# Re-pacing of background expert routing, row gathering and first fetches inside the expert-scoring blocks

A Trainium2 kernel in raw Bass, reviewed for correctness before it was run.

## The reference

~~~python
import math
import jax, jax.numpy as jnp
from jax import lax
import numpy as np
D_MODEL = 1024
BATCH = 1
SEQ = 1024
DEPTH = 1
DEC_BATCH = 1
DEC_SEQ = 32
PAST_LEN = 256
CHUNK = 64
Q_BLOCK = 128
SB_HEADS = 8
SB_HEAD_DIM = 64
SB_WIDTH = SB_HEADS * SB_HEAD_DIM
MLA_HEADS = 8
MLA_NOPE_DIM = 64
MLA_ROPE_DIM = 32
MLA_V_DIM = 64
MLA_Q_LORA = 384
MLA_KV_LORA = 256
MLA_WIDTH = MLA_HEADS * MLA_V_DIM
ROPE_THETA = 10000.0
PEER_HEADS = 8
PEER_N_KEYS = 128
PEER_N_EXPERTS = PEER_N_KEYS * PEER_N_KEYS
PEER_TOPK = 16
PEER_KEY_DIM = 256
PEER_HALF = PEER_KEY_DIM // 2
PEER_BLOCK = 128
ALPHA = (2.0 * DEPTH) ** 0.25
BETA = (8.0 * DEPTH) ** -0.25
EPS = 1e-5
NEG_INF = -1e30
IN_SIZES = (SB_WIDTH, SB_WIDTH, SB_WIDTH, MLA_Q_LORA, MLA_KV_LORA, MLA_ROPE_DIM, D_MODEL, D_MODEL)
IN_SPLITS = tuple(int(s) for s in np.cumsum(IN_SIZES)[:-1])
IN_WIDTH = int(sum(IN_SIZES))
kernel_name = "hybrid_stickbreak_mla_peer_stream_step"
def layer_norm(x, g, b):
    xf = x.astype(jnp.float32)
    mu = jnp.mean(xf, axis=-1, keepdims=True)
    var = jnp.mean(jnp.square(xf - mu), axis=-1, keepdims=True)
    return ((xf - mu) * lax.rsqrt(var + EPS) * g.astype(jnp.float32) + b.astype(jnp.float32)).astype(x.dtype)
def rms_norm(x, g):
    xf = x.astype(jnp.float32)
    ms = jnp.mean(jnp.square(xf), axis=-1, keepdims=True)
    return (xf * lax.rsqrt(ms + EPS) * g.astype(jnp.float32)).astype(x.dtype)
def rope(x, pos):
    half = x.shape[-1] // 2
    inv = ROPE_THETA ** (-jnp.arange(half, dtype=jnp.float32) / half)
    ang = pos.astype(jnp.float32)[:, None] * inv[None, :]
    shape = (ang.shape[0],) + (1,) * (x.ndim - 3) + (half,)
    cos = jnp.cos(ang).reshape(shape).astype(x.dtype)
    sin = jnp.sin(ang).reshape(shape).astype(x.dtype)
    x1, x2 = x[..., :half], x[..., half:]
    return jnp.concatenate([x1 * cos - x2 * sin, x1 * sin + x2 * cos], axis=-1)
def sweep_queries(attend, q_arrays, q_pos):
    tq = q_pos.shape[0]
    if tq <= Q_BLOCK or tq % Q_BLOCK != 0:
        return attend(*q_arrays, q_pos)
    nb = tq // Q_BLOCK
    def split(a):
        return jnp.swapaxes(a.reshape((a.shape[0], nb, Q_BLOCK) + a.shape[2:]), 0, 1)
    blocks = tuple(split(a) for a in q_arrays) + (q_pos.reshape(nb, Q_BLOCK),)
    out = lax.map(lambda args: attend(*args), blocks)
    out = jnp.swapaxes(out, 0, 1)
    return out.reshape((out.shape[0], tq) + out.shape[3:])
def stick_breaking_attend(q, k, v, q_pos, k_pos):
    z = jnp.einsum('bqhd,bkhd->bhqk', q, k, preferred_element_type=jnp.float32) * (SB_HEAD_DIM ** -0.5)
    causal = k_pos[None, :] < q_pos[:, None]
    log_beta = jax.nn.log_sigmoid(z)
    log_one_minus = jnp.where(causal, jax.nn.log_sigmoid(-z), 0.0)
    suffix = lax.cumsum(log_one_minus, axis=3, reverse=True) - log_one_minus
    a = jnp.where(causal, jnp.exp(log_beta + suffix), 0.0)
    return jnp.einsum('bhqk,bkhd->bqhd', a.astype(v.dtype), v)
def mla_attend(q_nope, q_pe, k_nope, k_pe, v, q_pos, k_pos):
    s = (jnp.einsum('bqhd,bkhd->bhqk', q_nope, k_nope, preferred_element_type=jnp.float32)
         + jnp.einsum('bqhr,bkr->bhqk', q_pe, k_pe, preferred_element_type=jnp.float32))
    s = s * ((MLA_NOPE_DIM + MLA_ROPE_DIM) ** -0.5)
    mask = (k_pos // CHUNK)[None, :] <= (q_pos // CHUNK)[:, None]
    p = jax.nn.softmax(jnp.where(mask, s, NEG_INF), axis=-1)
    return jnp.einsum('bhqk,bkhd->bqhd', p.astype(v.dtype), v)
def peer(h, peer_wq, peer_sub_keys, peer_u, peer_v):
    n = h.shape[0]
    nb = -(-n // PEER_BLOCK)
    hp = jnp.pad(h, ((0, nb * PEER_BLOCK - n), (0, 0))).reshape(nb, PEER_BLOCK, D_MODEL)
    def block(xb):
        q = (xb @ peer_wq).reshape(PEER_BLOCK, PEER_HEADS, 2, PEER_HALF)
        s = jnp.einsum('thcd,hckd->thck', q, peer_sub_keys, preferred_element_type=jnp.float32)
        s1, i1 = lax.top_k(s[:, :, 0], PEER_TOPK)
        s2, i2 = lax.top_k(s[:, :, 1], PEER_TOPK)
        cand_s = (s1[..., :, None] + s2[..., None, :]).reshape(PEER_BLOCK, PEER_HEADS, PEER_TOPK * PEER_TOPK)
        cand_i = (i1[..., :, None] * PEER_N_KEYS + i2[..., None, :]).reshape(PEER_BLOCK, PEER_HEADS, PEER_TOPK * PEER_TOPK)
        top_s, top_pos = lax.top_k(cand_s, PEER_TOPK)
        experts = jnp.take_along_axis(cand_i, top_pos, axis=-1)
        g = jax.nn.softmax(top_s, axis=-1).astype(xb.dtype)
        u = peer_u[experts]
        act = jax.nn.gelu(jnp.einsum('thkd,td->thk', u, xb), approximate=False)
        v = peer_v[experts]
        return jnp.einsum('thk,thkd->td', g * act, v)
    out = lax.map(block, hp).reshape(nb * PEER_BLOCK, D_MODEL)
    return out[:n]
def layer(x, q_pos, past, w_in, q_norm_g, w_uq, kv_norm_g, w_uk, w_uv, w_oa, w_ob, w_out,
          ln1_g, ln1_b, peer_wq, peer_sub_keys, peer_u, peer_v, ln2_g, ln2_b):
    b, t, _ = x.shape
    proj = x @ w_in
    sb_q, sb_k, sb_v, c_q, c_kv, k_r, g_a, g_b = jnp.split(proj, IN_SPLITS, axis=-1)
    sb_q = sb_q.reshape(b, t, SB_HEADS, SB_HEAD_DIM)
    sb_k = sb_k.reshape(b, t, SB_HEADS, SB_HEAD_DIM)
    sb_v = sb_v.reshape(b, t, SB_HEADS, SB_HEAD_DIM)
    q = (rms_norm(c_q, q_norm_g) @ w_uq).reshape(b, t, MLA_HEADS, MLA_NOPE_DIM + MLA_ROPE_DIM)
    q_nope = q[..., :MLA_NOPE_DIM]
    q_pe = rope(q[..., MLA_NOPE_DIM:], q_pos)
    ckv = rms_norm(c_kv, kv_norm_g)
    kpe = rope(k_r, q_pos)
    new_state = (sb_k, sb_v, ckv, kpe)
    if past is None:
        k_sb, v_sb, ckv_all, kpe_all = new_state
        k_pos = q_pos
    else:
        p_k, p_v, p_ckv, p_kpe = past
        k_sb = jnp.concatenate([p_k, sb_k], axis=1)
        v_sb = jnp.concatenate([p_v, sb_v], axis=1)
        ckv_all = jnp.concatenate([p_ckv, ckv], axis=1)
        kpe_all = jnp.concatenate([p_kpe, kpe], axis=1)
        k_pos = jnp.concatenate([jnp.arange(p_k.shape[1], dtype=jnp.int32), q_pos])
    tk = ckv_all.shape[1]
    k_nope = (ckv_all @ w_uk).reshape(b, tk, MLA_HEADS, MLA_NOPE_DIM)
    v_mla = (ckv_all @ w_uv).reshape(b, tk, MLA_HEADS, MLA_V_DIM)
    o_a = sweep_queries(lambda qb, pb: stick_breaking_attend(qb, k_sb, v_sb, pb, k_pos), (sb_q,), q_pos)
    o_b = sweep_queries(lambda qn, qe, pb: mla_attend(qn, qe, k_nope, kpe_all, v_mla, pb, k_pos),
                        (q_nope, q_pe), q_pos)
    merged = (jax.nn.sigmoid(g_a) * (o_a.reshape(b, t, SB_WIDTH) @ w_oa)
              + jax.nn.sigmoid(g_b) * (o_b.reshape(b, t, MLA_WIDTH) @ w_ob))
    h = layer_norm(ALPHA * x + merged @ w_out, ln1_g, ln1_b)
    ff = peer(h.reshape(b * t, D_MODEL), peer_wq, peer_sub_keys, peer_u, peer_v).reshape(b, t, D_MODEL)
    y = layer_norm(ALPHA * h + ff, ln2_g, ln2_b)
    return y, new_state
def setup_inputs(seed: int = 0) -> dict:
    key = jax.random.key(seed)
    ks = jax.random.split(key, 24)
    nrm = jax.random.normal
    f32 = jnp.float32
    w_in = jnp.concatenate([
        nrm(ks[0], (DEPTH, D_MODEL, 2 * SB_WIDTH), f32) * D_MODEL ** -0.5,
        nrm(ks[1], (DEPTH, D_MODEL, SB_WIDTH), f32) * (D_MODEL ** -0.5 * BETA),
        nrm(ks[2], (DEPTH, D_MODEL, IN_WIDTH - 3 * SB_WIDTH), f32) * D_MODEL ** -0.5,
    ], axis=-1)
    return {
        "x_prompt": nrm(ks[3], (BATCH, SEQ, D_MODEL), f32),
        "x_sample": nrm(ks[4], (DEC_BATCH, DEC_SEQ, D_MODEL), f32),
        "cache_sb_k": nrm(ks[5], (DEPTH, DEC_BATCH, PAST_LEN, SB_HEADS, SB_HEAD_DIM), f32),
        "cache_sb_v": nrm(ks[6], (DEPTH, DEC_BATCH, PAST_LEN, SB_HEADS, SB_HEAD_DIM), f32) * BETA,
        "cache_mla_ckv": nrm(ks[7], (DEPTH, DEC_BATCH, PAST_LEN, MLA_KV_LORA), f32),
        "cache_mla_kpe": nrm(ks[8], (DEPTH, DEC_BATCH, PAST_LEN, MLA_ROPE_DIM), f32),
        "w_in": w_in,
        "q_norm_g": 1.0 + 0.01 * nrm(ks[9], (DEPTH, MLA_Q_LORA), f32),
        "w_uq": nrm(ks[10], (DEPTH, MLA_Q_LORA, MLA_HEADS * (MLA_NOPE_DIM + MLA_ROPE_DIM)), f32) * MLA_Q_LORA ** -0.5,
        "kv_norm_g": 1.0 + 0.01 * nrm(ks[11], (DEPTH, MLA_KV_LORA), f32),
        "w_uk": nrm(ks[12], (DEPTH, MLA_KV_LORA, MLA_HEADS * MLA_NOPE_DIM), f32) * MLA_KV_LORA ** -0.5,
        "w_uv": nrm(ks[13], (DEPTH, MLA_KV_LORA, MLA_HEADS * MLA_V_DIM), f32) * (MLA_KV_LORA ** -0.5 * BETA),
        "w_oa": nrm(ks[14], (DEPTH, SB_WIDTH, D_MODEL), f32) * (SB_WIDTH ** -0.5 * BETA),
        "w_ob": nrm(ks[15], (DEPTH, MLA_WIDTH, D_MODEL), f32) * (MLA_WIDTH ** -0.5 * BETA),
        "w_out": nrm(ks[16], (DEPTH, D_MODEL, D_MODEL), f32) * (D_MODEL ** -0.5 * BETA),
        "ln1_g": 1.0 + 0.01 * nrm(ks[17], (DEPTH, D_MODEL), f32),
        "ln1_b": 0.01 * nrm(ks[18], (DEPTH, D_MODEL), f32),
        "peer_wq": nrm(ks[19], (DEPTH, D_MODEL, PEER_HEADS * PEER_KEY_DIM), f32) * D_MODEL ** -0.5,
        "peer_sub_keys": nrm(ks[20], (DEPTH, PEER_HEADS, 2, PEER_N_KEYS, PEER_HALF), f32) * PEER_HALF ** -0.5,
        "peer_u": nrm(ks[21], (DEPTH, PEER_N_EXPERTS, D_MODEL), f32) * D_MODEL ** -0.5,
        "peer_v": nrm(ks[22], (DEPTH, PEER_N_EXPERTS, D_MODEL), f32) * BETA,
        "ln2_g": 1.0 + 0.01 * nrm(ks[23], (DEPTH, D_MODEL), f32),
        "ln2_b": 0.01 * nrm(jax.random.fold_in(ks[23], 1), (DEPTH, D_MODEL), f32),
    }
def reference(x_prompt, x_sample, cache_sb_k, cache_sb_v, cache_mla_ckv, cache_mla_kpe,
              w_in, q_norm_g, w_uq, kv_norm_g, w_uk, w_uv, w_oa, w_ob, w_out, ln1_g, ln1_b,
              peer_wq, peer_sub_keys, peer_u, peer_v, ln2_g, ln2_b):
    past_len = cache_sb_k.shape[2]
    pos_prompt = jnp.arange(x_prompt.shape[1], dtype=jnp.int32)
    pos_sample = past_len + jnp.arange(x_sample.shape[1], dtype=jnp.int32)
    y_p, y_s = x_prompt, x_sample
    states_p, states_s = [], []
    for l in range(DEPTH):
        w = (w_in[l], q_norm_g[l], w_uq[l], kv_norm_g[l], w_uk[l], w_uv[l], w_oa[l], w_ob[l], w_out[l],
             ln1_g[l], ln1_b[l], peer_wq[l], peer_sub_keys[l], peer_u[l], peer_v[l], ln2_g[l], ln2_b[l])
        y_p, st_p = layer(y_p, pos_prompt, None, *w)
        past = (cache_sb_k[l], cache_sb_v[l], cache_mla_ckv[l], cache_mla_kpe[l])
        y_s, st_s = layer(y_s, pos_sample, past, *w)
        states_p.append(st_p)
        states_s.append(st_s)
    sb_k_p = jnp.stack([s[0] for s in states_p])
    sb_v_p = jnp.stack([s[1] for s in states_p])
    ckv_p = jnp.stack([s[2] for s in states_p])
    kpe_p = jnp.stack([s[3] for s in states_p])
    sb_k_s = jnp.stack([s[0] for s in states_s])
    sb_v_s = jnp.stack([s[1] for s in states_s])
    ckv_s = jnp.stack([s[2] for s in states_s])
    kpe_s = jnp.stack([s[3] for s in states_s])
    return (y_p, y_s, sb_k_p, sb_v_p, ckv_p, kpe_p, sb_k_s, sb_v_s, ckv_s, kpe_s)
_drawn_inputs = setup_inputs
def setup_inputs(seed=0):
    import zlib
    import numpy as np
    out = dict(_drawn_inputs(seed))
    spreads = {}
    factors = {'cache_sb_k': 4.814,
     'cache_sb_v': 2.985,
     'cache_mla_kpe': 2.955,
     'q_norm_g': 8.0,
     'kv_norm_g': 5.64,
     'ln2_g': 5.734,
     'ln2_b': 5.545}
    for name, (base, spread) in spreads.items():
        noise = np.random.default_rng([zlib.crc32(name.encode()), seed]).standard_normal(out[name].shape)
        drawn = base * np.exp(spread * noise) if base else spread * noise
        out[name] = __import__('jax').numpy.asarray(drawn.astype(out[name].dtype))
    for name, factor in factors.items():
        out[name] = (out[name] * factor).astype(out[name].dtype)
    return out
~~~

## The kernel before

This version passed the check below.

Parts that the change does not touch are left out, as marked.

~~~python
from contextlib import ExitStack
import concourse.bass as bass
from concourse import mybir
F32 = mybir.dt.float32
BF16 = mybir.dt.bfloat16
U32 = mybir.dt.uint32
ALU = mybir.AluOpType
ACT = mybir.ActivationFunctionType
AX = mybir.AxisListType.X
P = 128
D = 1024
KC = D // P
SEQ, NEW, PAST = 1024, 32, 256
TOKENS = SEQ + NEW
TILES = SEQ // P
SAMPLE = TILES
HEADS, HD = 8, 64
SBW = HEADS * HD
QL, KVL, RD = 384, 256, 32
QC, VC = QL // P, KVL // P
MD = HD + RD
CHUNK = 64
PKEYS, TOPK, EXPERTS = 128, 16, 128 * 128
ET = EXPERTS // P
ALPHA = 2.0 ** 0.25
EPS = 1e-5
MLA_SCALE = float(MD) ** -0.5
FAR = -1.0e30
LOWEST = -3.0e38
WIDE, FIRST = 8, 0xF8
GROUPS = ((0, 1, SAMPLE), (2, 3, 4), (5, 6, 7))
DENSE_TILES = (1, 2, 3)
DENSE = len(DENSE_TILES)
GATHERED = (0, SAMPLE, 4, 5, 6, 7)
EXP_LN = "natural_log_exp_and_others"
FG = 108512
SCORE_STAGES = 6
def rows_of(tile):
    return P if tile < TILES else NEW
class Memory:
    BASE = 16512
# ... lines 42 to 63 left out
def sems(nc, stack, *names, ids=None):
    return [stack.enter_context(nc.semaphore(n, num=None if ids is None else next(ids))) for n in names]
def banks(nc, stack, name, n):
    return [stack.enter_context(nc.psum_tensor(f"{name}{i}", [P, 512], F32)) for i in range(n)]
def hybrid_stream_step(nc, a):
    mem = Memory(nc)
    a["mla_keys"] = nc.dram_tensor("mla_keys", (MD, HEADS, SEQ), F32).ap()
    a["mla_values"] = nc.dram_tensor("mla_values", (SEQ, SBW), F32).ap()
    a["h_rows"] = nc.dram_tensor("h_rows", (TOKENS, D), F32).ap()
    a["peer_scores"] = nc.dram_tensor("peer_scores", ((TILES + 1) * HEADS, P, 2 * PKEYS), F32).ap()
    a["dense_hT"] = nc.dram_tensor("dense_hT", (P, KC, P * DENSE), F32).ap()
    a["sample_sums"] = nc.dram_tensor("sample_sums", (P, D), F32).ap()
# ... lines 76 to 129 left out
    f["w_out"] = at(f"w_out{n}", FG + 36864, [P, KC, D])
    f["ln1_g"] = at(f"ln1_g{n}", FG + 69632, [P, D])
    f["ln1_b"] = at(f"ln1_b{n}", FG + 73728, [P, D])
    f["hT"] = at(f"hT{n}", FG + 86016, [P, KC, W])
    f["xT"] = at(f"xT{n}", FG + 38912, [P, KC, W])
    f["w_in"] = [at(f"w_in_block{2 * n + i}", FG + 51200 + 16384 * i, [P, KC, 512]) for i in range(2)]
    f["w_o"] = [at(f"w_o{5 * n + i}", FG + x, [P, 2, 4, P]) for i, x in enumerate((99712, 104416 - FG, 0, 4096, 8192))]
    f["gates"] = [at(f"gates{4 * n + i}", FG + x, [P, 2, W]) for i, x in enumerate((82432, 77824, 12288, 15360))]
    halves = ((77824, 81920), (99712, 104416 - FG), (0, 4096), (8192, 12288))
    f["wq"] = [[at(f"wq_half{8 * n + 2 * i + c}", FG + x, [P, KC // 2, 2 * PKEYS]) for c, x in enumerate(xs)] for i, xs in enumerate(halves)]
    f["sub"] = at(f"sub_keysT_first{n}", FG + 98304, [P, 2, PKEYS])
    f["subs"] = at(f"sub_keysT_all{n}", FG + 31744, [P, HEADS - 1, 2, PKEYS])
    return f
class Experts:
    RING, LAG = 9, 4
    NORM_AFTER = 10
    IDS = 176
    SLOTS, FLATS = 22, 8
    STAGE_OPS = (2, 4, 2, 4, 1, 2, 1, 3, 1, 1, 1, 1)
    SOFTMAX_AFTER, INDEX_AFTER = 6, 11
    SHARES = (
        ((0, "scores"), 8, 1, 6, 8),
        ((1, "project"), 44, 1, 7, 44), ((1, "stick"), 24, 2, 2, 24), ((1, "mla_project"), 8, 1, 1, 10), ((1, "mla"), 22, 2, 2, 24),
        ((1, "merge"), 22, 1, 0, 20), ((1, "scores"), 27, 1, 3, 16),
        ((2, "project"), 39, 1, 8, 56), ((2, "stick"), 28, 2, 5, 60), ((2, "mla_project"), 7, 1, 1, 20), ((2, "mla"), 25, 2, 5, 56),
        ((2, "merge"), 16, 1, 2, 34), ((2, "scores"), 28, 1, 3, 30),
        ((3, "dense"), 1000, 1, 21, 112),
    )
    OWN_AFTER = 0.35
    def __init__(self, nc, mem, stack, a, m):
        self.nc, self.a, self.m = nc, a, m
        self.ring = mem.at("expert_rows", 4064, [P, self.RING, 2 * D])
        self.h = [mem.at(f"h_tile{i}", 77792 + 4096 * i, [P, D]) for i in range(2)]
        self.acc = [mem.at(f"ff_sum{i}", 85984 + 4096 * i, [P, D]) for i in range(2)]
        self.sc = [mem.at(f"expert_scores{i}", 94176 + 1024 * i, [P, 2, PKEYS]) for i in range(2)]
        at = lambda name, offset, shape, dtype=F32: mem.at(name, 96224 + offset, shape, dtype)
        self.best = at("best", 0, [P, 2, TOPK])
        self.besti = at("best_index", 128, [P, 2, TOPK], U32)
        self.pos = at("pair_position", 384, [P, TOPK], U32)
        self.keyed = at("keyed_index", 448, [P, 2, TOPK + 1], U32)
        self.pick = at("picked", 704, [P, TOPK, 2], U32)
        self.expert = at("expert_f", 832, [P, TOPK])
        self.top = at("top_scores", 896, [P, TOPK])
# ... lines 173 to 176 left out
        self.apart = at("key_distances", 1536, [P, TOPK, 2, TOPK + 1], U32)
        small = lambda name, k, dtype=F32: mem.at(name, 100320 + 64 * k, [P, TOPK], dtype)
        self.index = [small(f"picked_index{i}", i, U32) for i in range(self.SLOTS)]
        self.gate = [small(f"expert_gate{i}", 22 + i) for i in range(self.SLOTS)]
# ... lines 181 to 204 left out
    def lay_out(self):
        self.units = [(n, t, h) for n, t in enumerate(GATHERED) for h in (range(HEADS) if t != SAMPLE else (0, 4))]
        self.n_rows = TOPK * len(self.units)
        self.tile_first = {n: min(u for u, x in enumerate(self.units) if x[0] == n) * TOPK for n in range(len(GATHERED))}
        self.tile_last = {n: max(u for u, x in enumerate(self.units) if x[0] == n) * TOPK + TOPK - 1 for n in range(len(GATHERED))}
        self.normed = [n for n, t in enumerate(GATHERED) if t != SAMPLE]
        self.places, self.place_of, self.gains_at = [], {}, {}
        due = {self.tile_last[n] + self.NORM_AFTER: n for n in self.normed}
        for x in range(self.n_rows + self.NORM_AFTER + 1):
            if x < self.n_rows:
                self.place_of[x] = len(self.places)
                self.places.append(("row", x))
            if x in due:
                self.gains_at[due[x]] = len(self.places)
                self.places.append(("gains", due[x]))
        self.landed = []
        total = [0] * self.RING
# ... lines 222 to 230 left out
        self.fetch_at = {step: [p for p in ps if p < len(self.places)] for step, ps in freed.items()}
        heads = lambda *tiles: [(t, h) for h in range(HEADS) for t in tiles]
        ahead = lambda first, *others: [(first, 0)] + [
            x for h in range(HEADS) for x in ([(first, h + 1)] if h + 1 < HEADS else []) + [(t, h) for t in others]]
        self.routes = [*ahead(0, 1), (SAMPLE, 0), (SAMPLE, 4), *heads(4, 2, 3), *heads(5), *heads(6), *heads(7)]
        self.N_STAGES = len(self.STAGE_OPS)
        count, self.count = 0, {}
        for r in range(len(self.routes)):
            for n in range(self.N_STAGES):
                count += self.STAGE_OPS[n]
                self.count[r, n] = count
        self.route_of_unit = [self.routes.index((t, h)) for n, t, h in self.units]
        self.dense_routes = [r for r, (t, h) in enumerate(self.routes) if t in DENSE_TILES]
        self.beside, row, quantum = {}, 0, 0
        for block, rows, batch, heads, _ in self.SHARES:
            rows = min(rows, self.n_steps - row)
            quanta = min(heads * self.N_STAGES, len(self.routes) * self.N_STAGES - quantum)
            self.beside[block] = []
            end, routed = row + rows, quantum + quanta
            held = row + int(self.OWN_AFTER * rows) if block[1] == "scores" and block[0] else row
            while row < end or quantum < routed:
                m = min(batch, end - row)
                due = self.routed_before(row + m - 1) if row < end else 0
                if row == end or quantum < due or (row >= held and (routed - quantum) * (end - held) > (end - row) * quanta):
                    assert quantum < routed, (block, row, quantum, due)
                    self.beside[block].append(("route", *divmod(quantum, self.N_STAGES)))
                    quantum += 1
                else:
                    self.beside[block].append(("rows", row, m))
                    row += m
        assert row == self.n_steps and quantum == len(self.routes) * self.N_STAGES, (row, self.n_steps, quantum)
        self.lay_out_loads()
    def lay_out_loads(self):
        home = {t: n for n, tiles in enumerate(GROUPS) for t in tiles}
        points = [(block, i, e) for block, *_ in self.SHARES for i, e in enumerate(self.beside[block])]
        opened = {g: next(k for k, (block, _, e) in enumerate(points)
                          if block[0] > g or (block == (g, "scores") and (g == 0 or e[0] == "route"))) for g in range(len(GROUPS))}
        k_of = {e: k for k, (_, _, e) in enumerate(points) if e[0] == "route"}
        k_of |= {("row", s): k for k, (_, _, e) in enumerate(points) if e[0] == "rows" for s in range(e[1], e[1] + e[2])}
        key = lambda k: (points[k][0], points[k][1])
        self.scores_at, self.h_at, self.scatter_at = {}, {}, {}
        for r, (t, h) in enumerate(self.routes):
            k = max(k_of["route", r - 1, 0] if r >= 2 else 0, opened[home[t]])
            assert k <= k_of["route", r, 0], (r, t, h)
            self.scores_at.setdefault(key(k), []).append(r)
        for n, t in enumerate(GATHERED):
            k = max(k_of["row", self.tile_first[n - 1] + 8] if n >= 2 else 0, opened[home[t]])
            assert n == 0 or k < k_of["row", self.tile_first[n]], (n, t)
            self.h_at.setdefault(key(k), []).append(n)
        waiting, credit = [], 0.0
        work = lambda e: 4.0 * e[2] if e[0] == "rows" else 1.0
        share = {block: gates / min(sum(work(e) for e in self.beside[block]), 280.0) for block, _, _, _, gates in self.SHARES}
        for k, (block, i, e) in enumerate(points):
            credit += share[block] * work(e)
            while waiting and credit >= 1:
                credit -= 1
                self.scatter_at.setdefault(key(k), []).append(waiting.pop(0))
            credit = min(credit, 1.0)
            if e[0] == "route" and e[1] in self.dense_routes and e[2] == self.N_STAGES - 1:
                waiting += [(e[1], c) for c in range(TOPK)]
        assert not waiting
    def routed_before(self, row):
        u = min(row + self.RING - self.LAG + 5, self.n_rows - 1) // TOPK
        return (self.route_of_unit[u] + 1) * self.N_STAGES
    def stage_ids(self, block):
# ... lines 296 to 299 left out
    def begin(self, g, stage):
# ... lines 301 to 305 left out
        self.table = None
    def upto(self, engine, part):
        start, end = self.at[engine], int(len(self.events) * part + 1e-6)
        self.at[engine] = max(start, end)
        return self.events[start:end]
    def dve(self, part):
        for e in self.upto("DVE", part):
            if e[0] == "rows":
                for s in range(e[1], e[1] + e[2]):
                    self.dve_row(self.nc.vector, s)
            else:
                self.route_stage(self.nc.vector, e[1], e[2])
    def act(self, part):
        for e in self.upto("ACT", self.last_part if part < 1 else 1):
            if e[0] == "rows":
                self.act_rows(self.nc.scalar, range(e[1], e[1] + e[2]))
            elif e[2] == self.SOFTMAX_AFTER:
                self.act_softmax(self.nc.scalar, e[1])
            elif e[2] == self.INDEX_AFTER:
                self.act_index(self.nc.scalar, e[1])
        self.last_part = part
    def exp_ln(self, act):
        if self.table != EXP_LN:
            act.preload_act_table_set(EXP_LN)
            self.table = EXP_LN
    def pool(self):
        pool = self.nc.gpsimd
        for i, e in enumerate(self.events):
            for r in self.scores_at.get((self.block, i), []):
                self.load_scores(pool, r)
            for n in self.h_at.get((self.block, i), []):
                self.load_h(pool, n)
            if e[0] == "rows" and e[1] == 0:
                for p in range(self.RING):
                    self.fetch(pool, p)
            for s in range(e[1], e[1] + e[2]) if e[0] == "rows" else ():
                for p in self.fetch_at.get(s, []):
                    pool.wait_ge(self.used, p - self.RING + 1)
                    self.fetch(pool, p)
                self.store(pool, s)
            for r, k in self.scatter_at.get((self.block, i), []):
                self.scatter(pool, r, k)
    def load_scores(self, pool, r):
        t, h = self.routes[r]
        if r >= 2:
            pool.wait_ge(self.fine, self.count[r - 2, 1])
        stores = [(tile, head) for tiles in GROUPS for head in range(HEADS) for tile in tiles]
        for head in (h,) if t != SAMPLE else (h + 2, h + 3):
            n = stores.index((t, head))
            pool.wait_ge(self.m["scores_stored"][n % SCORE_STAGES], 16 * (n // SCORE_STAGES + 1))
        pool.dma_start(self.sc[r % 2][:].rearrange("p c n -> p (c n)"), self.a["peer_scores"][t * HEADS + h]).then_inc(self.sc_in[r % 2], 16)
    def load_h(self, pool, n):
        t = GATHERED[n]
        if n >= 2:
# ... lines 360 to 367 left out
    def fetch(self, pool, p):
# ... lines 369 to 374 left out
        u, k = x // TOPK, x % TOPK
        n, t, h = self.units[u]
        if k == 0:
            pool.wait_ge(self.indexed, self.route_of_unit[u] + 1)
# ... lines 379 to 382 left out
    def store(self, pool, s):
        n = self.norm_at.get(s - self.NORM_AFTER - 2)
        if n is not None:
            t = GATHERED[n]
            pool.wait_ge(self.y_done, self.normed.index(n) + 1)
# ... lines 388 to 403 left out
    def act_softmax(self, act, r):
# ... lines 405 to 418 left out
        act.wait_ge(self.soft, 4 * r + 4)
        for out, part, picks in self.outputs(r, self.gate, self.gate_s, self.dgate):
            gates = act.activation(out, self.top[part, picks], ACT.Exp, bias=self.shift[part, :])
        gates.then_inc(self.shared, 1)
    def act_index(self, act, r):
        t, h = self.routes[r]
        act.wait_ge(self.fine, self.count[r, self.INDEX_AFTER])
        for out, part, picks in self.outputs(r, self.index, self.index_s, self.flat):
            if t in DENSE_TILES:
                d = DENSE_TILES.index(t)
                index = act.activation(out, self.expert[part, picks], ACT.Identity, bias=self.m["token"][:, d:d + 1], scale=float(P * DENSE))
            else:
                index = act.copy(out, self.expert[part, picks])
        index.then_inc(self.indexed, 1)
    def outputs(self, r, plain, sample, dense):
# ... lines 434 to 448 left out
    def act_rows(self, act, steps):
# ... lines 450 to 453 left out
        rows = [x for x in steps if x < self.n_rows]
        if rows and rows[0] // TOPK != rows[-1] // TOPK:
            for x in rows:
                self.activate(act, [x])
# ... lines 458 to 461 left out
    def activate(self, act, rows):
        u, k, m = rows[0] // TOPK, rows[0] % TOPK, len(rows)
        n, t, h = self.units[u]
        gate = self.gate_s[h // 4] if t == SAMPLE else self.gate[u % self.SLOTS]
        act.wait_ge(self.dotted, rows[-1] + 1)
# ... lines 467 to 479 left out
    def norm_on_act(self, act, s):
        n = self.norm_at.get(s - 3)
        if n is not None:
            i = self.normed.index(n)
            st = self.st[i % 2]
# ... lines 485 to 489 left out
        n = self.norm_at.get(s - 6)
        if n is not None:
            i = self.normed.index(n)
            row = self.acc[n % 2][:]
            act.wait_ge(self.bias_done, i + 1)
            act.activation(row, row, ACT.Identity, bias=self.st[i % 2][:, 12:13], scale=self.st[i % 2][:, 15:16]).then_inc(self.scaled, 1)
    def dve_row(self, dve, s):
        if s < self.n_rows:
            n, t, h = self.units[s // TOPK]
            p = self.place_of[s]
            place = self.ring[:, p % self.RING, 0:D]
# ... lines 501 to 509 left out
        if 0 <= y < self.n_rows:
            n, t, h = self.units[y // TOPK]
            p, total = self.place_of[y], self.acc[n % 2][:]
            if y == self.tile_first[n]:
# ... lines 514 to 519 left out
    def norm_on_dve(self, dve, s):
        n = self.norm_at.get(s - 1)
        if n is not None:
            i, row = self.normed.index(n), self.acc[n % 2]
            dve.wait_ge(self.used, self.place_of[self.tile_last[n]] + 1)
            for c in range(2):
                dve.bn_stats(self.st[i % 2][:, 6 * c:6 * c + 6], row[:, 512 * c:512 * (c + 1)]).then_inc(self.step, 1)
        n = self.norm_at.get(s - 2)
        if n is not None:
            i = self.normed.index(n)
            dve.wait_ge(self.step, 3 * i + 2)
            dve.bn_aggr(self.st[i % 2][:, 12:14], self.st[i % 2][:, 0:12]).then_inc(self.step, 1)
        n = self.norm_at.get(s - 5)
        if n is not None:
            i = self.normed.index(n)
            st = self.st[i % 2]
            dve.wait_ge(self.rstd_done, i + 1)
            dve.tensor_scalar(st[:, 12:13], st[:, 12:13], st[:, 15:16], -1.0, ALU.mult, ALU.mult).then_inc(self.bias_done, 1)
        n = self.norm_at.get(s - self.NORM_AFTER)
        if n is not None:
            i, row, p = self.normed.index(n), self.acc[n % 2][:], self.gains_at[n]
            dve.wait_ge(self.scaled, i + 1)
            dve.wait_ge(self.got[p % self.RING], self.landed[p])
            dve.tensor_tensor(row, row, self.ring[:, p % self.RING, 0:D], ALU.mult).then_inc(self.gained, 1)
        n = self.norm_at.get(s - self.NORM_AFTER - 1)
        if n is not None:
            i, row, p = self.normed.index(n), self.acc[n % 2][:], self.gains_at[n]
            dve.wait_ge(self.gained, i + 1)
# ... lines 548 to 551 left out
    def route_stage(self, dve, r, n):
# ... lines 553 to 555 left out
        if n == 0:
            dve.wait_ge(self.sc_in[r % 2], 16 * (r // 2 + 1))
        if n == 4 and r > 0:
            dve.wait_ge(self.shared, r)
        if n == 11 and r > 0:
            dve.wait_ge(self.indexed, r)
        dve.nop(nofuse=True)
# ... lines 563 to 604 left out
def wait_for_scores(engine, m, groups):
    units = HEADS * sum(len(tiles) for tiles in GROUPS[:groups])
    for i in range(SCORE_STAGES):
        if units:
            engine.wait_ge(m["scores_stored"][i], 16 * units // SCORE_STAGES)
def project(nc, mem, a, m, f, g, bg, earlier):
    bg.begin(g.n, "project")
    with ExitStack() as s:
        W = g.width
# ... lines 614 to 616 left out
        NB = 8
# ... lines 618 to 630 left out
        N = len(plan)
# ... lines 632 to 770 left out
        def _(act):
            n = done = 0
            load(act, 1, 1)
            for e, (b, kind, col, j) in enumerate(plan):
# ... lines 775 to 801 left out
                bg.act((e + 1) / N)
def fill_zeros(pool, a, m, part, parts):
    cells = a["gates_by_expert"].rearrange("(n p r c) o -> n p r (c o)", p=P, r=4, c=1024)
    fills = EXPERTS * P * DENSE // (P * 4096)
    for n in range(fills * part // parts, fills * (part + 1) // parts):
        pool.dma_start(cells[n], m["zero"][:].unsqueeze(1).broadcast_to([P, 4, 1024])).then_inc(m["zero_done"], 16)
def stick_attend(nc, mem, a, m, f, g, bg, upto):
    bg.begin(g.n, "stick")
    with ExitStack() as s:
# ... lines 811 to 818 left out
        N = len(items)
        E, S, R, A = 4, 6, 8, 4
# ... lines 821 to 825 left out
        Z = 6
# ... lines 827 to 833 left out
        rest_upto = lambda n: sum(1 for k in range(n + 1) if not items[k][7])
        def scores(u):
            for x in range(4):
                for n in (2 * u, 2 * u + 1):
# ... lines 838 to 921 left out
        def _(dve):
            ends = [n for n in range(N) if items[n][7]]
            zeros = 0
            for t in range(N + 6):
# ... lines 926 to 934 left out
                if t < N:
# ... lines 936 to 941 left out
                    nc.vector.scalar_tensor_tensor(own, zb[t % Z][0:rows, cols], 0.0, e[t % E][0:rows, cols],
                                                   ALU.max, ALU.add).then_inc(sp_done, 1)
                    dve.wait_ge(sp_done, t + 1)
                    if diag:
# ... lines 946 to 960 left out
def mla_project(nc, mem, a, m, f, g, bg):
    bg.begin(g.n, "mla_project")
    with ExitStack() as s:
# ... lines 964 to 977 left out
        NB = 6
# ... lines 979 to 993 left out
        N = len(plan)
# ... lines 995 to 1102 left out
        def _(dve):
# ... lines 1104 to 1111 left out
            for n, (kind, h, at, width) in enumerate(plan):
                if kind in "rs":
# ... lines 1114 to 1116 left out
                    side = kind == "s"
                    nc.vector.tensor_tensor(part[side][:], ps[n % NB][:, 0:W], f["sin" if side else "cos"][:], ALU.mult).then_inc(turned, 1)
                if kind == "s":
                    dve.wait_ge(turned, 2 * h + 2)
                    for x in range(4):
                        quarter = slice(RD * x, RD * (x + 1))
                        nc.vector.tensor_tensor(f["mqT"][HD:MD, 4 * h + x, :], part[0][quarter, :], part[1][quarter, :], ALU.add).then_inc(roped, 1)
                bg.dve((n + 1) / N)
def mla_attend(nc, mem, a, m, f, g, bg):
    bg.begin(g.n, "mla")
    with ExitStack() as s:
        items = [(i, h) for i in g.tiles for h in range(HEADS)]
        N = len(items)
# ... lines 1130 to 1140 left out
        sp = [s.enter_context(nc.psum_tensor(f"score_ps{3 * g.n + i}", [P, 1024], F32)) for i in range(3)]
# ... lines 1142 to 1150 left out
        def _(sp):
# ... lines 1152 to 1154 left out
            for to, at, n in g.runs:
                sp.dma_start(f["gates"][0][:, :, to:to + n], a["gatesT"].rearrange("(g k p) t -> k p g t", g=2, p=P)[0][:, :, at:at + n]).then_inc(m["sig0_in"], 16)
            sp.wait_ge(m["mla_stored"], 32 * min(g.n + 1, len(GROUPS) - 1))
        @block.gpsimd
        def _(pool):
# ... lines 1160 to 1165 left out
        def _(pe):
            def scores(t):
                i, h = items[t]
                r = rows_of(i)
# ... lines 1170 to 1207 left out
        def _(act):
            for t in range(N + 2):
# ... lines 1210 to 1220 left out
                if 0 <= n < N:
# ... lines 1222 to 1225 left out
                    for y, part in enumerate(parts(i)):
                        act.wait_ge(t_done, copies_before[n] + y + 1)
                        if i < TILES:
                            nc.scalar.copy(pT[n % 3][:, 512 * y:512 * y + P * len(part)], tp[:, 0:P * len(part)]).then_inc(t_copied, 1)
                        else:
                            nc.scalar.copy(pT[n % 3][0:NEW, 0:r], tp[0:NEW, 0:r])
# ... lines 1232 to 1243 left out
        def _(dve):
            cut = 0
            for t in range(N + 2):
                if t < N:
# ... lines 1248 to 1251 left out
                    if i < TILES:
                        nc.vector.memset(sp[t % 3][0:CHUNK, nk - CHUNK:nk], -FAR).then_inc(masked, 1)
                        cut += 1
                        dve.wait_ge(masked, cut)
                    nc.vector.tensor_reduce(nm[0:r, t:t + 1], sp[t % 3][0:r, 0:nk], AX, ALU.min).then_inc(nm_done, 1)
                n = t - 2
                if n >= 0 and items[n][1] == HEADS - 1:
                    i = items[n][0]
                    r = rows_of(i)
                    dve.wait_ge(p_done, n + 1)
                    at = slice(HEADS * turn(i), HEADS * (turn(i) + 1))
                    nc.vector.reciprocal(ri[0:r, at], rs[0:r, at]).then_inc(inv_done, 1)
                bg.dve(min(1.0, (t + 1) / N))
def h_stores(groups, i):
    return sum((len(tiles) + 1 - i) // 2 for tiles in GROUPS[:groups])
# ... lines 1267 to 1270 left out
def merge_norm(nc, mem, a, m, f, g, bg):
    bg.begin(g.n, "merge")
    with ExitStack() as s:
        W, T = g.width, len(g.tiles)
        WB, GB = 5, 4
        wo, sig, w_out, gain, b = f["w_o"], f["gates"], f["w_out"], f["ln1_g"], f["ln1_b"]
        runs_before = sum(1 + (0 in tiles) for tiles in GROUPS[:g.n])
        part = [mem.at(f"gated{4 * g.n + i}", FG + 18432 + 1536 * i, [P, W]) for i in range(4)]
        x = [mem.at(f"h_stage{3 * g.n + i}", FG + at, [P, D]) for i, at in enumerate((4096, 8192, 0))]
        st = [mem.at(f"stats{3 * g.n + i}", FG + 99328 + 64 * i, [P, 16]) for i in range(T)]
# ... lines 1281 to 1294 left out
        after = {0: [], **{j: [(j - 1, n) for n in range(T)] for j in range(1, 5)}, 5: [(4, 0)], 6: [(5, 0), (4, 1)],
                 7: [(6, 0), (5, 1), (7, 0), (6, 1), (7, 1), (4, 2), (5, 2), (6, 2), (7, 2)]}
        share = lambda j: 0.93 * (j + 1) / KC
        block = s.enter_context(nc.Block(no_gpsimd_drain=True))
        @block.sync
# ... lines 1300 to 1353 left out
        def _(pe):
# ... lines 1355 to 1358 left out
            for j in range(KC):
# ... lines 1360 to 1365 left out
                for i, o in enumerate((f["oaT"], f["obT"])):
                    if j == 0 and i == 1:
                        pe.wait_ge(ri_copied, 1)
                        for q in range(4):
# ... lines 1370 to 1428 left out
        def _(dve):
# ... lines 1430 to 1432 left out
            for j in range(KC):
# ... lines 1434 to 1437 left out
                for i in range(2):
                    nc.vector.tensor_tensor(part[2 * (j % 2) + i][:], mp[i][:, 0:W], sig[j % GB][:, i, :], ALU.mult).then_inc(gated, 1)
                dve.wait_ge(gated, 2 * (j + 1))
                nc.vector.tensor_tensor(f["mergedT"][:, j, :], part[2 * (j % 2)][:], part[2 * (j % 2) + 1][:], ALU.add).then_inc(merged, 1)
                bg.dve(share(j))
            dve.wait_ge(ln_in, 32)
# ... lines 1444 to 1458 left out
                nc.vector.scalar_tensor_tensor(row, row, s_[0:r, 12:13], gain[0:r, :], ALU.subtract, ALU.mult).then_inc(centred, 1)
                dve.wait_ge(centred, n + 1)
                dve.wait_ge(rstd_done, n + 1)
                nc.vector.scalar_tensor_tensor(row, row, s_[0:r, 15:16], b[0:r, :], ALU.mult, ALU.add).then_inc(h_done, 1)
            bg.dve(1)
def score_experts(nc, mem, a, m, f, g, bg, following):
    bg.begin(g.n, "scores")
    with ExitStack() as s:
        W, T = g.width, len(g.tiles)
        i0 = 2 * g.n
        wq = f["wq"]
        qT = [mem.at(f"peer_qT{i0 + i}", FG + 18432 + 3072 * i, [P, 2, W]) for i in range(2)]
        SB = SCORE_STAGES
        stage = [mem.at(f"score_stage{SB * g.n + i}", FG + 24576 + 1024 * i, [P, 2 * PKEYS]) for i in range(SB)]
        qp = banks(nc, s, f"peer_q_ps{g.n}_", 4)
        scp = banks(nc, s, f"peer_score_ps{g.n}_", 4)
        q_filled, q_copied, scored, kept = sems(nc, s, "q_filled", "q_copied", "scored", "scores_kept", ids=bg.ids)
        wq_in = sems(nc, s, "wq_in_a", "wq_in_b", "wq_in_c", "wq_in_d", ids=bg.ids)
        sub_in, = sems(nc, s, "sub_keys_in", ids=bg.ids)
        sc_out, stored = m["scores_stored"], HEADS * sum(len(tiles) for tiles in GROUPS[:g.n]) // SB
        block = s.enter_context(nc.Block(no_gpsimd_drain=True))
        units = HEADS * T
        lead = T if g.n == 0 else 0
        part = lambda n: max(0.0, (n + 1 - lead) / (units - lead))
        def kept_at(t, h):
            if t == SAMPLE:
                return a["peer_scores"][SAMPLE * HEADS + h // 4 * 4][NEW * (h % 4):NEW * (h % 4 + 1), :]
            return a["peer_scores"][t * HEADS + h]
        @block.sync
        def _(sp):
            for i in range(2):
                sp.wait_ge(m["h_stored"][i], 16 * h_stores(g.n + 1, i))
            load_queries(sp, a, wq[2], 2, wq_in[2])
            sp.dma_start(f["subs"][:], a["sub_keysT"].rearrange("(h c p) n -> p h c n", h=HEADS, c=2)[:, 1:HEADS]).then_inc(sub_in, 16)
            load_queries(sp, a, wq[3], 3, wq_in[3])
            for g2, f2 in following:
                for to, at, n in g2.runs:
                    sp.dma_start(f2["xT"][:, :, to:to + n], a["xT"].rearrange("(k p) t -> p k t", p=P)[:, :, at:at + n]).then_inc(m["x_in"], 16)
                sp.dma_start(f2["w_in"][0][:], a["w_in"].rearrange("(k p) c -> p k c", p=P)[:, :, 0:SBW]).then_inc(m["w0_in"], 16)
            if not following:
                sp.dma_start(m["dense_hT_in"][:], a["dense_hT"]).then_inc(m["hTd_in"], 16)
                for e in range(2):
                    sp.dma_start(m["key_columns"][e][:], a["key_columns"][e]).then_inc(m["keys_in"][e], 16)
            for h in range(4, HEADS):
                sp.wait_ge(q_filled, 2 * (h - 3))
# ... lines 1504 to 1526 left out
                    if h == 1:
                        pe.wait_ge(m["sub0_in"], 16 * (g.n + 1))
                    elif h == 2:
                        pe.wait_ge(sub_in, 16)
                    for x, t in enumerate(g.tiles):
                        n, at, r = T * (h - 1) + x, g.at[t], rows_of(t)
                        if n >= 4:
                            pe.wait_ge(kept, n - 3)
                        for c in range(2):
                            mm = nc.tensor.matmul(scp[n % 4][0:r, PKEYS * c:PKEYS * (c + 1)], qT[(h - 1) % 2][:, c, at:at + r],
                                                  f["sub"][:, c, :] if h == 1 else f["subs"][:, h - 2, c, :], start=True, stop=True)
                        mm.then_inc(scored, 1)
        @block.scalar
        def _(act):
            for h in range(HEADS + 1):
                if h < HEADS:
                    for c in range(2):
                        act.wait_ge(q_filled, 2 * h + c + 1)
                        if h >= 2:
                            act.wait_ge(scored, T * (h - 1))
                        nc.scalar.copy(qT[h % 2][:, c, :], qp[2 * (h % 2) + c][:, 0:W]).then_inc(q_copied, 1)
                if h >= 1:
                    for x, t in enumerate(g.tiles):
                        n, r = T * (h - 1) + x, rows_of(t)
                        act.wait_ge(scored, n + 1)
                        if n >= SB:
                            act.wait_ge(sc_out[n % SB], 16 * (stored + n // SB))
                        nc.scalar.copy(stage[n % SB][0:r, :], scp[n % 4][0:r, 0:2 * PKEYS]).then_inc(kept, 1)
                        act.wait_ge(kept, n + 1)
                        act.dma_start(kept_at(t, h - 1), stage[n % SB][0:r, :]).then_inc(sc_out[n % SB], 16)
                        bg.act(part(n))
        @block.vector
        def _(dve):
            for n in range(units):
                bg.dve(part(n))
def dense_experts(nc, mem, a, m, bg):
    bg.begin(len(GROUPS), "dense")
    with ExitStack() as s:
        W = P * DENSE
        LAG, CATCH_UP = 20, 16
        KB, VB, GB, AB = 5, 5, 4, LAG + 5
        keys, hTd, keys_in = m["key_columns"], m["dense_hT_in"], m["keys_in"]
        vals = [mem.at(f"dense_value_rows{i}", FG + 4096 * i, [P, D]) for i in range(VB)]
        gts = [mem.at(f"dense_gates{i}", FG + 20480 + 1536 * i, [P, W]) for i in range(GB)]
        w = [mem.at(f"dense_weights{i}", FG + (26624 + 1536 * i if i < 8 else 71680 + 1536 * (i - 8)), [P, W]) for i in range(AB)]
        st = mem.at("stats_last", FG + 103936, [P, DENSE + 1, 16])
        y = [mem.at(f"y_tile{i}", FG + 51200 + 4096 * i, [P, D]) for i in range(DENSE + 1)]
        ln_g, ln_b = (mem.at(n, FG + 38912 + 4096 * i, [P, D]) for i, n in enumerate(("ln2_g", "ln2_b")))
        up = banks(nc, s, "dense_act_ps", 2)
        out = [s.enter_context(nc.psum_tensor(f"dense_out_ps{i}", [P, D], F32)) for i in range(DENSE)]
        (filled, gelud, gated, v_filled, summed, res, step, log_done, rstd_done, centred, y_done, y_out, tile_summed) = sems(
            nc, s, "dense_filled", "dense_gelu", "dense_weighed", "dense_out_filled", "sample_summed", "l_res", "l_step", "l_log",
            "l_rstd", "l_centred", "l_done", "l_out", "dense_tile_summed", ids=bg.ids)
        vals_in = sems(nc, s, *[f"dense_values_in{i}" for i in range(VB)], ids=bg.ids)
        gts_in = sems(nc, s, *[f"dense_gates_in{i}" for i in range(GB)], ids=bg.ids)
        hd_in, s_in, ln_in = sems(nc, s, "dense_h_in", "sample_sums_in", "ln2_in", ids=bg.ids)
        block = s.enter_context(nc.Block())
        order = [SAMPLE, *DENSE_TILES]
        ahead = lambda it: 2 + min(4, max(0, it - (ET + LAG - CATCH_UP)))
        weighed = lambda it: min(ET, max(0, it - LAG + ahead(it) + 1))
        part = lambda it: ((min(it + 1, ET) + max(0, it + 1 - LAG)) / (2 * ET + 3) if it < ET + LAG - 6 else
                           0.985 if it == ET + LAG - 6 else 1.0)
        @block.sync
# ... lines 1590 to 1669 left out
        def _(act):
            wait_for_scores(act, m, len(GROUPS))
            for it in range(ET + LAG):
                if it < ET:
# ... lines 1674 to 1677 left out
                    nc.scalar.activation(w[it % AB][:], up[it % 2][:, 0:W], ACT.Gelu).then_inc(gelud, 1)
                bg.act(part(it))
            for k in range(len(order)):
                root(act, k)
        @block.vector
        def _(dve):
# ... lines 1684 to 1703 left out
            for it in range(ET + LAG):
                for e in range(weighed(it - 1), weighed(it)):
                    dve.wait_ge(gelud, e + 1)
                    dve.wait_ge(gts_in[e % GB], 16 * (e // GB + 1))
                    nc.vector.tensor_tensor(w[e % AB][:], w[e % AB][:], gts[e % GB][:], ALU.mult).then_inc(gated, 1)
                bg.dve(part(it))
                if it == ET + LAG - 6:
                    dve.wait_ge(s_in, 64)
# ... lines 1712 to 1721 left out
def kernel(x_prompt, x_sample, cache_sb_k, cache_sb_v, cache_mla_ckv, cache_mla_kpe, w_in, q_norm_g, w_uq, kv_norm_g,
# ... lines 1723 to 1765 left out
    a = {k: nc.dram_tensor(f"in_{k}", v.shape, F32, kind="ExternalInput").ap() for k, v in arrays.items()}
    a["gates_by_expert"] = nc.dram_tensor("gates_by_expert", (EXPERTS * P * DENSE, 1), F32).ap()
    a["dense_acts"] = nc.dram_tensor("dense_acts", (EXPERTS, P * DENSE), F32).ap()
    a["gatesT"] = nc.dram_tensor("gatesT", (2 * D, TOKENS), F32).ap()
    outs = {"out_y": (TOKENS, D), "out_kT": (SBW, TOKENS), "out_v": (TOKENS, SBW), "out_ckvT": (KVL, TOKENS), "out_kpeT": (RD, TOKENS)}
    for k, shape in outs.items():
        a[k] = nc.dram_tensor(k, shape, F32, kind="ExternalOutput").ap()
# ... lines 1773 to 1782 left out
~~~

## The change

The change uses the idle Vector engine in the scoring blocks more fully. In the first group all six heads of routing run before any expert row, and the row share drops from 8 to 4. The first ring of expert rows is fetched as soon as the third route opens. Scalar-engine background work is spread over a finer clock, with a slot after each query copy and each score store, while the Vector engine takes its whole background list at once.

~~~diff
--- before.py
+++ after.py
@@ -147,9 +147,9 @@
     SLOTS, FLATS = 22, 8
     STAGE_OPS = (2, 4, 2, 4, 1, 2, 1, 3, 1, 1, 1, 1)
     SOFTMAX_AFTER, INDEX_AFTER = 6, 11
     SHARES = (
-        ((0, "scores"), 8, 1, 6, 8),
+        ((0, "scores"), 4, 1, 6, 8),
         ((1, "project"), 44, 1, 7, 44), ((1, "stick"), 24, 2, 2, 24), ((1, "mla_project"), 8, 1, 1, 10), ((1, "mla"), 22, 2, 2, 24),
         ((1, "merge"), 22, 1, 0, 20), ((1, "scores"), 27, 1, 3, 16),
         ((2, "project"), 39, 1, 8, 56), ((2, "stick"), 28, 2, 5, 60), ((2, "mla_project"), 7, 1, 1, 20), ((2, "mla"), 25, 2, 5, 56),
         ((2, "merge"), 16, 1, 2, 34), ((2, "scores"), 28, 1, 3, 30),
@@ -250,9 +250,9 @@
             held = row + int(self.OWN_AFTER * rows) if block[1] == "scores" and block[0] else row
             while row < end or quantum < routed:
                 m = min(batch, end - row)
                 due = self.routed_before(row + m - 1) if row < end else 0
-                if row == end or quantum < due or (row >= held and (routed - quantum) * (end - held) > (end - row) * quanta):
+                if row == end or quantum < due or (not block[0] and quantum < routed) or (row >= held and (routed - quantum) * (end - held) > (end - row) * quanta):
                     assert quantum < routed, (block, row, quantum, due)
                     self.beside[block].append(("route", *divmod(quantum, self.N_STAGES)))
                     quantum += 1
                 else:
@@ -334,9 +334,9 @@
             for r in self.scores_at.get((self.block, i), []):
                 self.load_scores(pool, r)
             for n in self.h_at.get((self.block, i), []):
                 self.load_h(pool, n)
-            if e[0] == "rows" and e[1] == 0:
+            if e == ("route", 2, 0):
                 for p in range(self.RING):
                     self.fetch(pool, p)
             for s in range(e[1], e[1] + e[2]) if e[0] == "rows" else ():
                 for p in self.fetch_at.get(s, []):
@@ -1476,11 +1476,10 @@
         wq_in = sems(nc, s, "wq_in_a", "wq_in_b", "wq_in_c", "wq_in_d", ids=bg.ids)
         sub_in, = sems(nc, s, "sub_keys_in", ids=bg.ids)
         sc_out, stored = m["scores_stored"], HEADS * sum(len(tiles) for tiles in GROUPS[:g.n]) // SB
         block = s.enter_context(nc.Block(no_gpsimd_drain=True))
-        units = HEADS * T
-        lead = T if g.n == 0 else 0
-        part = lambda n: max(0.0, (n + 1 - lead) / (units - lead))
+        lead, whole = (3.0, 8.8) if g.n == 0 else (0.0, 8.2)
+        part = lambda head: min(0.999, max(0.0, (head - lead) / (whole - lead)))
         def kept_at(t, h):
             if t == SAMPLE:
                 return a["peer_scores"][SAMPLE * HEADS + h // 4 * 4][NEW * (h % 4):NEW * (h % 4 + 1), :]
             return a["peer_scores"][t * HEADS + h]
@@ -1544,8 +1543,9 @@
                         act.wait_ge(q_filled, 2 * h + c + 1)
                         if h >= 2:
                             act.wait_ge(scored, T * (h - 1))
                         nc.scalar.copy(qT[h % 2][:, c, :], qp[2 * (h % 2) + c][:, 0:W]).then_inc(q_copied, 1)
+                        bg.act(part(h + 0.45 * (c + 1)))
                 if h >= 1:
                     for x, t in enumerate(g.tiles):
                         n, r = T * (h - 1) + x, rows_of(t)
                         act.wait_ge(scored, n + 1)
@@ -1553,13 +1553,13 @@
                             act.wait_ge(sc_out[n % SB], 16 * (stored + n // SB))
                         nc.scalar.copy(stage[n % SB][0:r, :], scp[n % 4][0:r, 0:2 * PKEYS]).then_inc(kept, 1)
                         act.wait_ge(kept, n + 1)
                         act.dma_start(kept_at(t, h - 1), stage[n % SB][0:r, :]).then_inc(sc_out[n % SB], 16)
-                        bg.act(part(n))
+                        bg.act(part(h + 0.92 + 0.03 * x))
+            bg.act(1.0)
         @block.vector
         def _(dve):
-            for n in range(units):
-                bg.dve(part(n))
+            bg.dve(1.0)
 def dense_experts(nc, mem, a, m, bg):
     bg.begin(len(GROUPS), "dense")
     with ExitStack() as s:
         W = P * DENSE
~~~

## The check

The check is the build for the chip, then a run in the instruction-level simulator with its race detector on. The run must end, and the outputs must be finite and agree with the reference within bounds. The ways it can end:

A. it passes
B. a data race: two accesses to the same memory (SBUF, PSUM or DRAM) that nothing orders, a PSUM bank conflict among them
C. a semaphore race: a wait that different increments can meet, or an increment or clear that is not ordered with a wait and can change what the wait sees
D. deadlock or hang: instructions wait on each other for ever, whether the build finds the cycle, the simulator stops, or the run times out
E. NaN or inf turns up in an output or on the way
F. wrong values: finite, but they differ from the reference by more than the check allows
G. a read of memory that was never written or still holds another tile's data, or an access out of bounds
H. the build refuses the kernel: no space, an operand or instruction that the hardware rules do not allow, or a check of the builder such as low-precision accumulation
I. the chip stops the program with an error

## The review, before the run

**Layout.** The head shares still sum to 66 routes, and the last share absorbs the four displaced rows. Later blocks start four rows lower, so the `routed_before` demands only loosen. The `h_at` asserts hold: tile 5 opens near row 276 and its first row is 288. The scatter list has ample credit left in the dense block. No build assert looks at risk.

**First fetch.** `e == ("route", 2, 0)` occurs once. `fetch` still waits `indexed >= 1`, and Pool has passed more waits by then than it had at row 0. The ring (4064 to 77792) lies below `FG`. Safe.

**Group 0, 76 events.** ACT lags one call through `last_part`.
- `act_index(0)` falls at the head 3.95 call. Scores (0,0), (0,1), (1,0) and (0,2) are stored by then.
- Routes 1 to 4 index at 4.92, 5.92, 6.92 and 7.92. Route 5 and rows 0 to 2 come at 8.95, and row 3 at the final call.
- The scatter of route 2 holds Pool until `indexed >= 3`. Load 4 is already issued, and load 5 is needed only later.

No cycle.

**Score stage, `scp` and `qT` reuse.** The waits on `sc_out`, `kept` and `scored` are unchanged. Safe.

**Group 1, the place that deserves least trust.** The block starts at row 4+44+24+8+22+22 = 124 and quantum 18·12 = 216, with 27 rows and 36 quanta, so 63 events. `held` is 124+9 = 133.
- At row 133 the test is 36·18 > 18·36, which is false. Rows 124 to 133 are therefore events 0 to 9.
- At row 134, 648 > 612 and then 630 > 612 hold, then 612 > 612 fails. Events 10 and 11 are routes (18,0) and (18,1), event 12 is row 134, and event 13 is a route stage.

`routes[18]` is (4,0): 16 entries from `ahead(0, 1)`, two sample entries, then `heads(4, 2, 3)`. In `GROUPS[1] = (2, 3, 4)` tile 4 is the third tile, so its head-0 scores are stored at h = 1, x = 2.

ACT calls with `whole = 8.2`, each executing the previous part:
- h=0, c=1: 0.45/8.2·63 gives 3 events.
- h=1, c=0: 0.9/8.2·63 gives 6.
- h=1, c=1: 1.45/8.2·63 = 11.1 gives 11.
- h=1, x=0, tile 2: 1.9/8.2·63 = 14.6 gives 14, so events 11 to 13 run here, row 134 among them.

At that last call `activate` issues `act.wait_ge(self.dotted, rows[-1] + 1)`, that is 135. The chain behind it is:
- DVE reaches row 134's dot only after route (18,0), which waits `sc_in[0] >= 16 * (18 // 2 + 1)` = 160. Nine earlier even-numbered loads give 144, so only load 18 satisfies it.
- Pool's `load_scores(18)` finds store index 26 and waits `scores_stored[2] >= 80`. Groups before this one supplied 64, so the missing 16 come from local n = 2.
- That store is ACT's `act.dma_start(kept_at(t, h - 1), ...)` at x = 2, later in the same ACT program than the wait on `dotted`.

ACT waits for DVE, DVE for Pool's load, and Pool for ACT's own later store. The cycle is in program order, so no timing avoids it. Only a lag inside the omitted head of `act_rows` could break it, and the visible `rows = [x for x in steps ...]` shows none.

The old pacing was safe. With `(n + 1) / 24` the x = 2 call brought ACT only to the end of the first 5 events, all rows that need no group-1 scores.

**Group 2.** Route 42 is (5,0), stored at x = 0 before the 14-event call. Load 43 needs (5,1) from h = 2. Until then ACT runs only to about row 278, which the ring's lookahead should cover. Likely safe.

**Numerics, shapes, dtypes.** Untouched. `units` has no visible remaining use in `score_experts`.

Chances: A 8%, B 2%, C 1%, D 85%, E 1%, F 1%, G 1%, H 1%, I 0%.

Forecast: D

## The result

The version deadlocked.

~~~text
DeadlockException: Deadlock detected!
simulate(): machine quiescent with 14 timeline(s) still parked — deadlock:
  core 0 I-10007: parked on SemWait { wait: SyncWait { sync_type: semaphore, id: 155, ant_name: Some("expert_scores_in0"), wait_mode: sem_ge_imm, wait_value: Some(160), wait_reg: None }, receive_overhead_ns: 11 }
  core 0 I-9152: parked on SemWait { wait: SyncWait { sync_type: semaphore, id: 216, ant_name: Some("q_filled"), wait_mode: sem_ge_imm, wait_value: Some(8), wait_reg: None }, receive_overhead_ns: 0 }
  core 0 I-9211: parked on SemWait { wait: SyncWait { sync_type: semaphore, id: 121, ant_name: Some("scores_stored2"), wait_mode: sem_ge_imm, wait_value: Some(80), wait_reg: None }, receive_overhead_ns: 8 }
  core 0 I-9407: parked on DeviceAcquire { device: Engine { engine: PE, component: WAIT_STAGE }, role: OTHER, parts: DeviceParts { mask: 65535, mode: 0 } }
  core 0 I-9407: parked on SemWait { wait: SyncWait { sync_type: semaphore, id: 219, ant_name: Some("scores_kept"), wait_mode: sem_ge_imm, wait_value: Some(2), wait_reg: None }, receive_overhead_ns: 29 }
  core 0 I-9408: parked on DeviceAcquire { device: Engine { engine: PE, component: WAIT_STAGE }, role: OTHER, parts: DeviceParts { mask: 65535, mode: 0 } }
  core 0 I-9410: parked on DeviceAcquire { device: Engine { engine: PE, component: WAIT_STAGE }, role: OTHER, parts: DeviceParts { mask: 65535, mode: 0 } }
  core 0 I-9641: parked on SemWait { wait: SyncWait { sync_type: semaphore, id: 134, ant_name: Some("dotted"), wait_mode: sem_ge_imm, wait_value: Some(135), wait_reg: None }, receive_overhead_ns: 8 }
  core 0 I-9644: parked on DeviceAcquire { device: Engine { engine: Activation, component: WAIT_STAGE }, role: OTHER, parts: DeviceParts { mask: 65535, mode: 0 } }
  Core 0: ACT waits for DVE, DVE waits for PL, PL waits for ACT.
  Core 0: ACT is stuck at I-9641 (Activation, kernel.py:468): dotted (Sem134) is 134 and must be >= 135. DVE I-10018 (TensorScalarPtr, kernel.py:506) would add 1, but comes 9 instructions after I-10007, where DVE is stuck; 537 more instructions would add to it.
  Core 0: DVE is stuck at I-10007 (EventSemaphore, just before kernel.py:571): expert_scores_in0 (Sem155) is 144 and must be >= 160. PL I-9211 (DMACopy, kernel.py:356) would add 16, but PL is stuck at it; 23 more instructions would add to it.
  Core 0: PL is stuck at I-9211 (DMACopy, kernel.py:356): scores_stored2 (Sem121) is 64 and must be >= 80. ACT I-9658 (DMACopy, kernel.py:1556) would add 16, but comes 9 instructions after I-9641, where ACT is stuck; 7 more instructions would add to it.
[cut]
~~~

## The repair

A later version passed the same check. Against the failing version:

~~~diff
--- before.py
+++ after.py
@@ -1,9 +1,10 @@
+import itertools
 from contextlib import ExitStack
 import concourse.bass as bass
 from concourse import mybir
 F32 = mybir.dt.float32
 BF16 = mybir.dt.bfloat16
 U32 = mybir.dt.uint32
 ALU = mybir.AluOpType
 ACT = mybir.ActivationFunctionType
 AX = mybir.AxisListType.X
@@ -300,18 +301,21 @@
     def begin(self, g, stage):
         self.ids = iter(self.stage_ids(self.blocks))
         self.blocks += 1
         self.block = (g, stage)
         self.events = self.beside.get(self.block, [])
         self.at, self.last_part = {"DVE": 0, "ACT": 0}, 0
         self.table = None
     def upto(self, engine, part):
         start, end = self.at[engine], int(len(self.events) * part + 1e-6)
+        if self.block[1] == "scores":
+            work = list(itertools.accumulate(4.0 * e[2] if e[0] == "rows" else 1.0 for e in self.events))
+            end = sum(done <= part * work[-1] + 1e-6 for done in work)
         self.at[engine] = max(start, end)
         return self.events[start:end]
     def dve(self, part):
         for e in self.upto("DVE", part):
             if e[0] == "rows":
                 for s in range(e[1], e[1] + e[2]):
                     self.dve_row(self.nc.vector, s)
             else:
                 self.route_stage(self.nc.vector, e[1], e[2])
~~~

## Which parts matter

Each of these was run through the same check:

- only the part of the repair at lines 1 to 1 (from `from contextlib import ExitStack`) of the failing version: deadlocked, as before

## Why

The fault is the Scalar engine's place in the background list during group 1's score block. The causing lines are `lead, whole = (3.0, 8.8) if g.n == 0 else (0.0, 8.2)`, the new `part`, the added `bg.act(part(h + 0.45 * (c + 1)))` and the changed `bg.act(part(h + 0.92 + 0.03 * x))`, the call in which ACT stops. Together they advance ACT through the list before the scores that list needs have been stored.

**The list.** The block starts at row 124 and quantum 216, with 27 rows and 36 stages, so it has 63 events. `held` is 133. Events 0 to 9 are rows 124 to 133, events 10 and 11 are route 18's stages 0 and 1, and event 12 is row 134.

**ACT's position.** `act` runs the previous call's part. At h = 1, x = 0 that part is 1.9/8.2, and 1.9/8.2·63 = 14.6. The call therefore brings ACT to the end of the first 14 events, row 134 among them, and `activate` waits for `dotted` to reach 135. The old `part(n)` gave 0 events at this call.

**Code order.**
- ACT: the wait for 135 is in the h = 1, x = 0 call. The store of tile 4, head 0, by `act.dma_start(kept_at(t, h - 1), ...)` is in trip h = 1, x = 2, later in the same stream. The tool puts it 9 instructions later.
- DVE: route 18's stage 0 waits for `sc_in[0]` to reach 16·(18 // 2 + 1) = 160. Row 134's dot follows it, 9 instructions on.
- Pool: `load_scores(18)` waits on the store of (4, 0). That store has index 26, so the wait is on `scores_stored2` for 16·(26 // 6 + 1) = 80.

So ACT waits for DVE's dot, DVE waits for Pool's load, and Pool waits for ACT's later store. The observed values match: `dotted` 134, `expert_scores_in0` 144, `scores_stored2` 64. PE is parked on `scores_kept` >= 2. It had passed the wait for 1, so ACT had kept one tile's scores and was in the x = 0 call. PE and the `q_filled` >= 8 waiter are stuck downstream.

**The repair.** The working lines are those in `upto`. In a score block the part is now a fraction of weighted work: 4 per row, 1 per stage. Group 1 has 27·4 + 36 = 144 units, and row 134 ends at unit 46.
- At h = 1, x = 0 the limit is 1.9/8.2·144 = 33.4, which is 8 events.
- At h = 2, c = 1 it is 2.45/8.2·144 = 43.0, which is 12 events and still excludes row 134.
- At h = 2, x = 0 it is 50.9, which includes row 134. The (4, 0) store has already been issued in trip h = 1, x = 2.

This removes the cycle from ACT's program order, so it is a cure and not a silenced check. It is a cure by pacing: no assertion in the code printed ties a row's place on ACT to the stores needed by the routes listed before it (row 134 belongs to an earlier route than 18), so other shares could bring the cycle back (not run).

`import itertools` alone deadlocked as before. It only serves the new lines, which were not run without it.

**Lines without a part in it.** `bg.dve(1.0)` emits the same DVE order as the old loop, because that block's Vector program has no foreground work. The share change from 8 to 4 shifts the row numbers by four and leaves the shape of group 1's list unchanged. The route-first rule applies only to group 0, and the early first fetch is passed long before. None of these was reverted singly (not run). Reverting only the Scalar pacing was not run either.

## On a chip

The same program would hang on a chip, because the three waits close a cycle in the engines' own instruction order and no timing can break it. This rests on the code and on the Trainium skill: its architecture page says that each engine runs its own stream and synchronises only through semaphores, and its page on hangs lists unsatisfiable semaphore waits as a cause.

## The review in hindsight

The forecast was right and named the exact cycle, down to the values 135, 160 and 80.

Two steps decided it. The first was building the real event list for group 1, which shows row 134 standing behind route 18's first stages. The second was multiplying out ACT's position call by call, with the one-call lag of `last_part`: "1.9/8.2·63 = 14.6 gives 14, so events 11 to 13 run here, row 134 among them". Placing that wait before the x = 2 store in the same ACT program closed the cycle.

It also checked the old pacing at the same place and found it safe, which isolated the change as the cause. The claim that group 2 is "Likely safe" was not tested by the failing run, which stopped earlier.

## What to carry to other kernels

When background work is re-paced between foreground steps, list for each slot which items it now emits and compare them with what the same engine has issued so far. An engine must not wait on a result whose chain of inputs includes its own later instruction. A fraction of an event count is not a fraction of work: a list that opens with heavy items can carry an engine past a dependency earlier than the fraction suggests. Work the first trips out with real numbers, including any one-call lag.
